# A change to a kernel

A Trainium2 kernel in Tile. Each change is traced through the code before it is run; then its result is given, and at the end why.

## The inputs

From the reference program:

~~~python
D_MODEL = 1024
BATCH = 1
SEQ = 256
DEPTH = 2
N_HEADS = 16
HEAD_DIM = D_MODEL // N_HEADS
CONV_WIDTH = 31
D_FF = ((8 * D_MODEL // 3) + 127) // 128 * 128
N_EXPERTS = 8
TOP_K = 2
Q_BLOCK = 128
EPS = 1e-6
N_A_LAYERS = (DEPTH + 1) // 2
N_B_LAYERS = DEPTH - N_A_LAYERS
N_DENSE = (DEPTH + 1) // 2
N_MOE = DEPTH // 2
FORGET_BIAS_MEAN = 2.0
N_MIXERS = 2
N_POOL_LAYERS = (DEPTH + 1) // 2
N_ATTN_LAYERS = DEPTH // 2
POOL_WINDOWS = (2, 4, 8, 16)
N_POOL_GROUPS = len(POOL_WINDOWS)
POOL_GC = D_MODEL // N_POOL_GROUPS
HEAD_DIM_2 = 64
N_HEADS_2 = D_MODEL // HEAD_DIM_2
N_KV_HEADS = 4
N_GROUPS = N_HEADS_2 // N_KV_HEADS
WINDOW = 128
BLOCK = 128
QKV_DIM = (N_HEADS_2 + 2 * N_KV_HEADS) * HEAD_DIM_2
D_FF_2 = 2816
CONV_W = 3
RMS_EPS = 1e-6
_drawn_inputs = setup_inputs
def setup_inputs(seed=0):
    out = dict(first_inputs(seed))
    for name, value in second_inputs(seed + 1).items():
        if name != "x":
            out[name + "_2"] = value
    return out
def setup_inputs(seed=0):
    import zlib
    import numpy as np
    out = dict(_drawn_inputs(seed))
    spreads = {}
    factors = {'pool_b_2': 2.817, 'attn_b_qkv_2': 4.136, 'ffn_conv_b_2': 3.291}
    for name, (base, spread) in spreads.items():
        noise = np.random.default_rng([zlib.crc32(name.encode()), seed]).standard_normal(out[name].shape)
        drawn = base * np.exp(spread * noise) if base else spread * noise
        out[name] = jnp.asarray(drawn.astype(out[name].dtype))
    for name, factor in factors.items():
        out[name] = (out[name] * factor).astype(out[name].dtype)
    return out
~~~

## The kernel

This version passes the check below. Parts that the changes do not touch are left out, as marked.

~~~python
import numpy as np
import concourse.bass as bass
import concourse.tile as tile
from concourse import mybir
F32 = mybir.dt.float32
F32R = mybir.dt.float32r
I32 = mybir.dt.int32
AF = mybir.ActivationFunctionType
ALU = mybir.AluOpType
AX = mybir.AxisListType
PSUM = bass.MemoryType.PSUM
P = 128
S = 256
# ... lines 14 to 21 left out
TAPS = 31
HEAD_SCALE = 0.125
# ... lines 24 to 27 left out
HIGH_BUFS = 4
LOW_BUFS = 3
VECS = ["gm0", "gf0", "gkv", "gm1", "gf1", "gfin", "hm0", "hf0", "hm1", "hf1", "hfin"]
# ... lines 31 to 33 left out
CONST_B = [("pb", 8), ("psc", 8), ("bq", 8), ("bk", 2), ("sink", 16),
# ... lines 35 to 52 left out
def unit_plan():
    u = []
    for p in range(4):
        u.append(("conv", "colm", "conv_w_in", 1024 + 256 * p))
        u.append(("conv", "colm", "conv_w_in", 256 * p))
    for p in range(4):
        u.append(("conv", "row", "conv_w_out", 256 * p))
    def ffn(ph, gate, up, g0, u0, down):
        for p in range(NP_FF):
            u.append((ph, "col", gate, g0 + 256 * p))
            u.append((ph, "col", up, u0 + 256 * p))
            if p > 1:
                u.append((ph, "row", down, 256 * (p - 2)))
        for p in (NP_FF - 2, NP_FF - 1):
            u.append((ph, "row", down, 256 * p))
    ffn("ffn", "gate", "up", 0, 0, "down")
    for p in range(4):
        u.append(("att", "col", "w_kvf", 256 * p))
    for what in ATT1:
        if what[0] == "q":
            u.append(("att", "col", "w_q", 256 * int(what[1])))
        elif what[0] == "v":
            u.append(("att", "half", "w_kvf", (4 * int(what[2]), 1024 + 512 * int(what[1]))))
        elif what[0] == "o" and what[-1] != "+":
            u.append(("att", "row", "w_o", 256 * int(what[1])))
    for e in range(NE):
        for c in range(5):
            for w in ("mgate", "mup"):
                for k0 in (0, 4):
                    u.append(("moe", "half", (w, e), (k0, 512 * c)))
            for r in range(2):
                u.append(("moe", "row", ("mdown", e), 512 * c + 256 * r))
        for k0 in (0, 4):
            u.append(("moe", "both", e, (k0, 2560)))
        u.append(("moe", "row", ("mdown", e), 2560))
    u.append(("pool", "pool", "pool", 0))
    ffn("ffa", "in0", "in0", FF, 0, "out0")
    u.append(("at2", "col", "qkv", 1024))
    for what in ATT2:
        if what[0] == "q":
            u.append(("at2", "colq", "qkv", int(what[1])))
        elif what[0] == "v":
            u.append(("at2", "col", "qkv", 1280))
        elif what[0] == "o" and what[-1] != "+":
            u.append(("at2", "rowq", "o2", int(what[1])))
    ffn("ffb", "in1", "in1", FF, 0, "out1")
    return u
PLAN = unit_plan()
def moe_unit(e, c, part):
    return e * EXP_UNITS + 6 * c + part
def moe_order():
    seq = [(e, c) for e in range(NE) for c in range(6)]
    out = []
    for i, (e, c) in enumerate(seq):
# ... lines 107 to 113 left out
BAND = -1
def consumption(phases):
    order = []
    base = {}
    for i, (ph, *_r) in enumerate(PLAN):
        base.setdefault(ph, i)
    for ph in ("conv", "ffn", "att", "moe", "pool", "ffa", "at2", "ffb"):
        if ph not in phases:
            continue
        idx = [i for i, r in enumerate(PLAN) if r[0] == ph]
        if ph == "moe":
            order += [base["moe"] + k for k in moe_order()]
        elif ph == "pool":
            order += [BAND] + idx
        else:
            order += idx
    return order, base
def pack_weights(I):
# ... lines 132 to 143 left out
    ws = np.empty((len(PLAN), P, 2048), np.float32)
    cols = np.concatenate([np.arange(64 * h, 64 * h + 64) for h in QPERM])
    for i, (_ph, kind, name, a) in enumerate(PLAN):
# ... lines 147 to 151 left out
        if kind == "both":
            k0, n0 = a
            for j, w in enumerate((src["mgate", name], src["mup", name])):
# ... lines 155 to 198 left out
def pack_consts(I):
# ... lines 200 to 207 left out
    c.update({
        "gm0": vec(I["mix_norm"][0]), "gf0": vec(I["ffn_norm"][0]), "gkv": vec(I["kv_norm"]),
        "gm1": vec(I["mix_norm"][1]), "gf1": vec(I["ffn_norm"][1]), "gfin": vec(I["final_norm"]),
# ... lines 211 to 216 left out
        "pb": vec(I["pool_b_2"][0]), "psc": vec(I["pool_scale_2"][0]),
# ... lines 218 to 227 left out
    a = np.concatenate([c[n] for n, _ in CONST_A], axis=1)
    b = np.concatenate([c[n] for n, _ in CONST_B], axis=1)
    late = np.concatenate([c[n] for n, _ in CONST_C] + [c["hrow"]], axis=1)
    return np.ascontiguousarray(a), np.ascontiguousarray(b), np.ascontiguousarray(late)
def pack(I):
    I = {k: np.asarray(v) for k, v in I.items()}
    ca, cb, cc = pack_consts(I)
    x = np.ascontiguousarray(I["x"][0].reshape(S, NT, P).transpose(2, 1, 0))
    return {"xt": x, "band": band_constants(), "ca": ca, "cb": cb, "cc": cc, "ws": pack_weights(I)}
class Stream:
    def __init__(self, nc, pools, ws, band, order, native):
        self.nc, self.ws, self.band, self.order, self.native = nc, ws, band, order, native
        self.rawp, self.hp, self.lp = pools
# ... lines 241 to 246 stand in the diff
            return
        t = room
        if t is None:
            t = self.rawp.tile([P, 2048], F32, name="raw")
        else:
            self.beyond.add(i)
        if self.order[i] < 0:
            self.nc.sync.dma_start(out=t[:, 0:BANDS[4]], in_=self.band)
        else:
            self.nc.sync.dma_start(out=t, in_=self.ws[self.order[i]])
        self.raw[i] = t
        self.nload += 1
    def load_halves(self, between):
        for i in range(2):
            self.raw[i] = self.rawp.tile([P, 2048], F32, name="raw")
        for m in range(2):
            for i in range(2):
                w = slice(1024 * m, 1024 * m + 1024)
                self.nc.sync.dma_start(out=self.raw[i][:, w], in_=self.ws[self.order[i], :, w])
# ... lines 266 to 268 left out
    def fill(self):
        while self.nload < len(self.order):
# ... lines 271 to 273 left out
                self.load(self.spare.pop(0))
            else:
                break
    def lend(self, tiles):
        self.spare, self.lent = list(tiles), True
        self.fill()
# ... lines 280 to 301 stand in the diff
            self.nl += 1
        self.fill()
    def cur(self, ahead=0):
        i = self.pos + ahead
        return (self.raw[i], None) if i in self.native else (self.hi[i], self.lo[i])
    def adv(self):
        i = self.pos
        if i in self.native:
            self.raw.pop(i)
        else:
            self.hi.pop(i)
            self.lo.pop(i)
        self.pos += 1
# ... lines 315 to 324 left out
class Builder:
    def __init__(self, tc, A, phases, ctx):
# ... lines 327 to 331 left out
        self.hp = ep(tc.tile_pool(name="hp", bufs=HIGH_BUFS))
        self.lp = ep(tc.tile_pool(name="lp", bufs=LOW_BUFS))
        self.b8 = ep(tc.tile_pool(name="b8", bufs=6))
        self.wk = ep(tc.tile_pool(name="wk", bufs=2))
        self.sm = ep(tc.tile_pool(name="sm", bufs=3))
# ... lines 337 to 340 left out
        self.ca = self.cp.tile([P, NA], F32, name="ca")
        self.cb = self.cp.tile([P, NB], F32, name="cb")
        nv = 8 * len(VECS)
        nc.sync.dma_start(out=self.ca[:, 0:nv], in_=A["ca"][:, 0:nv])
        for b in range(2):
            nc.sync.dma_start(out=self.x[:, 4 * b:4 * b + 4, :], in_=A["xt"][:, 4 * b:4 * b + 4, :])
# ... lines 347 to 352 stand in the diff
        self.ident = self.c("ident")
        self.one = self.c("one")
        self.identr = self.cp.tile([P, P], F32R, name="identr")
        self.cmaskr = self.cp.tile([P, P], F32R, name="cmaskr")
        self.dummy = self.cp.tile([P, 1], F32, name="dummy")
        nc.gpsimd.memset(self.dummy, 0.0)
# ... lines 359 to 361 left out
    def c(self, name, i=0, n=None):
        if name in OFF_A:
            t, (o, w) = self.ca, OFF_A[name]
        elif name in OFF_C:
            t, (o, w) = self.cc, OFF_C[name]
        else:
            t, (o, w) = self.cb, OFF_B[name]
        if n is None:
            return t[:, o:o + w]
        return t[:, o + i:o + i + n]
    def big(self, dt, name):
        return self.b8.tile([P, 2048], dt, name=name, tag="b8")
# ... lines 374 to 381 left out
    def unit_B(self, tag, xs):
        H, L = self.st.cur()
        ps = self.bank(tag)
        for m in range(2):
            o = ps[:, m * S:(m + 1) * S]
            for k in range(NT):
                w = slice(k * 256 + m * P, k * 256 + m * P + P)
                a = slice(k * S, (k + 1) * S)
                if L is None:
# ... lines 391 to 394 left out
    def acc_new(self):
        return [self.bank("acc") for _ in range(4)]
    def unit_down(self, acc, acts, first, last, tiles=range(NT)):
        units = [self.st.cur(i) for i in range(len(acts))]
        for j in tiles:
            o = acc[j // 2][:, (j % 2) * S:(j % 2 + 1) * S]
            for i, (xh, xl) in enumerate(acts):
                H, L = units[i]
                for m in range(2):
                    w = slice(m * 1024 + j * P, m * 1024 + j * P + P)
                    a = slice(m * S, (m + 1) * S)
                    self.mm3(o, H[:, w], L[:, w], xh[:, a], xl[:, a],
                             first and i == 0 and m == 0 and j % 2 == 0, last and i == len(acts) - 1 and m == 1)
    def unit_down_rows(self, acc, acts, last, ts=range(2)):
        units = [self.st.cur(i) for i in range(len(acts))]
        for t in ts:
            for q in range(2):
                for i, (xh, xl) in enumerate(acts):
                    H, L = units[i]
                    for m in range(2):
                        a = slice(m * S + t * P, m * S + t * P + P)
                        w = slice(m * 1024 + q * 512, m * 1024 + q * 512 + 512)
                        self.mm3(acc[2 * t + q], xh[:, a], xl[:, a], H[:, w], L[:, w], False,
# ... lines 418 to 423 left out
    def parts(self):
        t = self.wk.tile([P, 1024], F32R, name="parts", tag="y4", bufs=3)
        return t[:, 0:512], t[:, 512:1024]
    def split(self, src, h, l):
        self.nc.scalar.activation(out=h, in_=src, func=AF.Copy)
        self.nc.vector.tensor_tensor(out=l, in0=src, in1=h.bitcast(F32), op=ALU.subtract)
    def rows(self, t, b):
        return t[:, b * 512:(b + 1) * 512]
    def x2(self, b):
        return self.x[:, 2 * b:2 * b + 2, :].rearrange("p a s -> p (a s)")
# ... lines 434 to 444 left out
    def plus(self, t, u):
        self.nc.vector.tensor_tensor(out=t, in0=t, in1=u, op=ALU.add)
        return t
    def fold(self, t):
        return self.plus(t[:, 0:S], t[:, S:2 * S])
    def rstd(self, ss):
        v = self.sm.tile([P, 2], F32, name="v")
        self.nc.vector.tensor_scalar(v, ss, 1.0 / D, EPS, op0=ALU.mult, op1=ALU.add)
# ... lines 453 to 455 left out
    def rsqrt(self, v, n=2):
# ... lines 457 to 460 left out
        nc.vector.tensor_scalar(y.bitcast(I32), yi, -1, 0x5F3759DF, op0=ALU.mult, op1=ALU.add)
        for _ in range(3):
# ... lines 463 to 471 left out
    def newton(self, v, y, n):
# ... lines 473 to 478 left out
        nc.vector.scalar_tensor_tensor(y2, b, 1.5, y, op0=ALU.add, op1=ALU.mult)
# ... lines 480 to 482 left out
    def bcast_mm(self, r, tag):
        ps = self.bank(tag)
        for t in range(2):
            self.mm(ps[:, t * P:(t + 1) * P], r[:, t:t + 1].to_broadcast([P, P]), self.ident, True, True)
        return ps
    def bcast_out(self, ps, name="rb"):
        rb = self.wk.tile([P, S], F32, name=name, tag="rb")
        self.nc.scalar.activation(out=rb, in_=ps[:, :S], func=AF.Copy)
        return rb
    def rb2(self, rb):
        return rb[:, None, :].to_broadcast([P, 2, S])
    def v2(self, t):
        return t.rearrange("p (a s) -> p a s", a=2)
    def square(self, b):
        sq = self.wk.tile([P, 512], F32, name="sq", tag="w1", bufs=4)
        self.nc.scalar.activation(out=sq, in_=self.x2(b), func=AF.Square)
        return sq
    def gained_h(self, b, gain, xs):
        for j in (2 * b, 2 * b + 1):
            self.nc.scalar.activation(out=xs[0][:, j * S:(j + 1) * S], in_=self.x[:, j, :], func=AF.Copy,
                                      scale=self.c(gain, j, 1))
    def gained_l(self, b, gain, xs):
        for j in (2 * b, 2 * b + 1):
            w = slice(j * S, (j + 1) * S)
            self.nc.vector.scalar_tensor_tensor(xs[1][:, w], self.x[:, j, :], self.c(gain, j, 1),
                                                xs[0][:, w].bitcast(F32), op0=ALU.mult, op1=ALU.subtract)
    def added(self, acc, bias=None):
        def upd(b):
            if bias is None:
                self.nc.vector.tensor_tensor(out=self.x2(b), in0=self.x2(b), in1=acc[b], op=ALU.add)
                return
            for j in (2 * b, 2 * b + 1):
                self.nc.vector.scalar_tensor_tensor(
                    self.x[:, j, :], acc[b][:, (j % 2) * S:(j % 2 + 1) * S],
                    self.c(bias, j, 1), self.x[:, j, :], op0=ALU.add, op1=ALU.add)
        return upd
    def residual(self, upd, gain):
        xs = (self.big(F32R, "xh"), self.big(F32R, "xl")) if gain else None
        sqs = []
        for b in range(4):
            if upd is not None:
                upd(b)
# ... lines 525 to 528 left out
            if b > 1:
                self.plus(sqs[0], sqs[b - 1])
            sqs.append(self.square(b))
        if xs:
            self.gained_l(3, gain, xs)
        total = self.fold(self.plus(sqs[0], sqs[3]))
# ... lines 535 to 538 left out
    def conv(self):
        nc, st = self.nc, self.st
        W = TAPS - 1 + S
        xg = self.big(F32, "xg")
        self.table(AF.Sigmoid)
        sqs = []
        for b in range(4):
            sqs.append(self.square(b))
# ... lines 547 to 549 left out
            if b:
                self.plus(sqs[0], sqs[b])
        total = self.fold(sqs[0])
        xr = self.big(F32, "xr")
        cc = self.big(F32, "cc")
        def emit(fs, n=99):
            while fs and n:
# ... lines 557 to 563 left out
        def diag(p, k0):
            dg = self.big(F32, "dg")
            n = min(8, PE_TAPS[p] - k0)
            def one(k):
                for m in range(2):
                    i = m * n + k
                    nc.scalar.activation(out=dg[:, i * P:(i + 1) * P], in_=self.ident, func=AF.Copy,
                                         scale=self.c("cwdw", (2 * p + m) * TAPS + k0 + k, 1))
# ... lines 572 to 585 left out
        def glu(p, gps, aps, up, m):
            w = slice(m * S, (m + 1) * S)
# ... lines 588 to 594 left out
            nc.scalar.activation(out=t, in_=g, func=AF.Sigmoid, bias=self.c("cbin", 8 + 2 * p + m, 1))
            nc.vector.scalar_tensor_tensor(up[:, m * W + TAPS - 1:(m + 1) * W], a, self.c("cbin", 2 * p + m, 1), t,
                                           op0=ALU.add, op1=ALU.mult)
        def tap_act(p, up, i):
            k = PE_TAPS[p] + i
            d = self.rows(cc, p) if i == 0 else self.wk.tile([P, 512], F32, name="pr", tag=("sg", "us")[i % 2])
            for m in range(2):
                w = self.c("cwdw", (2 * p + m) * TAPS + k, 1)
                o, u = d[:, m * S:(m + 1) * S], up[:, m * W + k:m * W + k + S]
                if i == 0:
                    nc.scalar.activation(out=o, in_=u, func=AF.Identity, scale=w, bias=self.c("cbdw", 2 * p + m, 1))
                else:
                    nc.scalar.activation(out=o, in_=u, func=AF.Copy, scale=w)
            if i:
                nc.gpsimd.tensor_tensor(out=self.rows(cc, p), in0=self.rows(cc, p), in1=d, op=ALU.add)
            if i > 2 or p:
                emit(diags, 1)
        def tap(p, up, m, k):
# ... lines 613 to 617 left out
            else:
                nc.vector.scalar_tensor_tensor(o, u, w, o, op0=ALU.mult, op1=ALU.add)
        def taps_add(p, *banks):
            for ps in banks:
                nc.vector.tensor_tensor(out=self.rows(cc, p), in0=self.rows(cc, p), in1=ps, op=ALU.add)
        def padded():
            up = self.wk.tile([P, 2 * W], F32, name="up", tag="w1", bufs=4)
# ... lines 625 to 633 left out
        def centre(b):
            nc.vector.tensor_tensor(out=self.v2(self.rows(cc, b)), in0=self.v2(self.rows(cc, b)),
                                    in1=self.rb2(mub), op=ALU.subtract)
        def squares(b):
            sq[b] = self.wk.tile([P, 512], F32, name="csq", tag="y4", bufs=3)
            nc.scalar.activation(out=sq[b], in_=self.rows(cc, b), func=AF.Square)
# ... lines 640 to 651 left out
        for p in range(4):
            gps, aps = self.bank("g"), self.bank("g")
            ups.append(padded())
            accs.append([self.bank("acc") for _ in range(2)])
            up = ups[p]
            if p == 0:
# ... lines 658 to 664 left out
                for b in range(4):
                    nc.vector.tensor_tensor(out=self.v2(self.rows(xr, b)), in0=self.v2(self.rows(xg, b)),
                                            in1=self.rb2(rb), op=ALU.mult)
# ... lines 668 to 714 left out
        for b in range(3):
            emit(left[1], 1)
            centre(b)
            squares(b)
# ... lines 719 to 722 left out
        for b in (1, 2):
            nc.gpsimd.tensor_tensor(out=sq[0], in0=sq[0], in1=sq[b], op=ALU.add)
        taps_add(3, lps)
        squares(3)
# ... lines 727 to 729 left out
        for col, t in ((0, self.rows(cc, 3)), (4, sq[3])):
            half = self.wk.tile([P, S], F32, name="half", tag="rb")
            nc.vector.tensor_tensor(out=half, in0=t[:, 0:S], in1=t[:, S:2 * S], op=ALU.add)
# ... lines 733 to 739 left out
        nc.vector.tensor_scalar(v, ss[:, 4:8:2], 1.0 / D, EPS, op0=ALU.mult, op1=ALU.add)
        d2 = self.sm.tile([P, 2], F32, name="dmu2")
        nc.vector.scalar_tensor_tensor(d2, d, -1.0, d, op0=ALU.mult, op1=ALU.mult)
        nc.vector.tensor_tensor(out=v, in0=v, in1=d2, op=ALU.add)
# ... lines 744 to 748 left out
        sh, sl = self.big(F32R, "sh"), self.big(F32R, "sl")
        def low(b):
            nc.vector.tensor_tensor(out=self.rows(sl, b), in0=self.rows(cc, b),
                                    in1=self.rows(sh, b).bitcast(F32), op=ALU.subtract)
        for b in range(4):
            w = self.v2(self.rows(cc, b))
            nc.vector.tensor_tensor(out=w, in0=w, in1=self.rb2(rb[:, 0:S]), op=ALU.mult)
            nc.vector.tensor_tensor(out=w, in0=w, in1=self.rb2(drb[:, 0:S]), op=ALU.subtract)
            for j in (2 * b, 2 * b + 1):
                o = cc[:, j * S:(j + 1) * S]
                nc.scalar.activation(out=o, in_=o, func=AF.Silu, scale=self.c("lng", j, 1),
                                     bias=self.c("lnb", j, 1))
# ... lines 761 to 777 left out
    def ffn(self, xs, total, conv=None, rows=None):
        nc, st = self.nc, self.st
# ... lines 780 to 787 left out
        def convolved(ps, tile0, name):
# ... lines 789 to 794 left out
            for m in range(2):
                nc.scalar.activation(out=o[:, m * S:(m + 1) * S], in_=up[:, m * W:m * W + S], func=AF.Identity,
                                     scale=self.c(f"fw{conv}", 3 * (tile0 + m), 1),
                                     bias=self.c(f"fb{conv}", tile0 + m, 1))
# ... lines 799 to 905 left out
    def gates_rows(self, dram, pair):
        t = self.wk.tile([P, 512], F32, name="ck", tag=("us", "sg")[pair % 2])
        src = dram[2 * pair:2 * pair + 2, :].rearrange("h s -> (h s)")[None, :].to_broadcast([P, 512])
        self.nc.gpsimd.dma_start(out=t, in_=src)
        return t
    def att_scores(self, q, qo, kt, ko, g, bias, top, low, sinks=None):
        nc = self.nc
        w = (slice(0, P), slice(P, 384))
        ss, tops, dens = [], {}, {}
        def score(i):
            half = slice(64 * (i % 2), 64 * (i % 2) + 64)
# ... lines 917 to 920 left out
            ss.append(bias(4 * g + i, ps))
        def maxima(i):
            m = tops[i] = self.sm.tile([P, 2], F32, name="mx", bufs=4)
            for t in range(2):
                yield lambda t=t: nc.vector.tensor_reduce(out=m[:, t:t + 1], in_=ss[i][:, w[t]], op=ALU.max, axis=AX.X,
                                                          negate=sinks is None)
            def last():
                nm = m if sinks is None else top(4 * g + i, m)
                dens[i] = self.softmax_exp(ss[i], nm, None if sinks is None else sinks[:, 4 * g + i:4 * g + i + 1])
            yield last
        def quotients(i):
            d, es = dens[i]
            if es is not None:
                yield lambda: nc.vector.tensor_tensor(out=d, in0=d, in1=es, op=ALU.add)
# ... lines 935 to 940 left out
        for i in range(6):
# ... lines 942 to 947 left out
            while a or b:
# ... lines 949 to 953 left out
    def softmax_exp(self, s, nm, sink):
        nc = self.nc
        d = self.sm.tile([P, 2], F32, name="den", bufs=4)
        for t in range(2):
            w = slice(0, P) if t == 0 else slice(P, 384)
            nc.scalar.activation(out=s[:, w], in_=s[:, w], func=AF.Exp, bias=nm[:, t:t + 1],
                                 accum_out=d[:, t:t + 1])
        es = None
        if sink is not None:
            es = self.sm.tile([P, 2], F32, name="es", bufs=4)
            nc.scalar.activation(out=es, in_=nm, func=AF.Exp, bias=sink)
        return d, es
    def att_transpose(self, s, pt, tag):
# ... lines 967 to 971 left out
        nc.scalar.activation(out=pt, in_=ps[:, 0:384], func=AF.Copy)
    def att_values(self, pts, v, vo):
        ps = self.bank("g")
        for i in range(4):
            half = slice(64 * (i % 2), 64 * (i % 2) + 64)
# ... lines 977 to 982 left out
    def att1(self, upd):
        nc, st = self.nc, self.st
# ... lines 985 to 987 left out
        nc.scalar.activation(out=self.identr, in_=self.ident, func=AF.Copy)
        nc.scalar.activation(out=self.cmaskr, in_=self.c("cmask"), func=AF.Copy)
        kv, total = self.residual(upd, "gkv")
        kt = self.big(F32, "kt")
        v = self.big(F32, "v")
        v3 = v.rearrange("p (t n) -> p t n", t=2)
        mx = (self.big(F32R, "mxh"), self.big(F32R, "mxl"))
        pss = []
        for p in range(4):
            pss.append(self.unit_B("g", kv))
# ... lines 998 to 1020 left out
        def v_unit(c, half):
            if half == 0:
                vps[c] = [self.bank("acc") for _ in range(2)]
# ... lines 1024 to 1026 left out
            if half == 1:
                for t in range(2):
                    nc.scalar.activation(out=v3[:, t, 512 * c:512 * c + 512], in_=vps[c][t], func=AF.Copy,
                                         scale=r[:, t:t + 1])
        def q_unit(g, tag):
# ... lines 1032 to 1034 left out
            nc.vector.scalar_tensor_tensor(self.v2(q), self.v2(ps), HEAD_SCALE, self.rb2(rb),
                                           op0=ALU.mult, op1=ALU.mult)
            return q
        def bias(h, ps):
            for c0 in (0, S):
                self.mm(ps[:, c0:c0 + P], self.identr, self.cmaskr, False, True)
            s = self.wk.tile([P, 384], F32, name="s", tag="w1", bufs=4)
            c = ck[h // 2]
            o = (h % 2) * S
            for t in range(2):
                w = slice(0, P) if t == 0 else slice(P, 384)
                nc.vector.scalar_tensor_tensor(s[:, w], ps[:, w], cq[:, 16 * t + h:16 * t + h + 1],
                                               c[:, o:o + P + t * P], op0=ALU.add, op1=ALU.subtract)
            return s
        def scores(g, q, low):
            out = self.att_scores(q, lambda i: (i // 2) * S, kt, lambda i: (2 * g + i // 2) * S, g, bias, None, low)
# ... lines 1051 to 1055 left out
    def att_core(self, order, q_unit, v_unit, scores, values):
        st = self.st
        q, ss, pts, os, acc = {}, {}, {}, {}, None
        for what in order:
# ... lines 1060 to 1064 left out
            elif what[0] == "q":
                q[g] = q_unit(g, "acc" if acc is None else "g")
# ... lines 1067 to 1073 left out
            elif what[0] == "t":
                pts[g] = []
                for i in range(4):
                    if i % 2 == 0:
                        pair = self.wk.tile([P, 768], F32, name="pt", tag="y4", bufs=3)
                    pt = pair[:, 384 * (i % 2):384 * (i % 2) + 384]
                    self.att_transpose(ss[g][i], pt, "acc" if acc is None else "g")
                    pts[g].append(pt)
# ... lines 1082 to 1084 left out
            else:
                if acc is None:
# ... lines 1087 to 1093 left out
    def ahead(self):
        if not self.loaded:
            self.st.lend([self.big(F32, "ahead") for _ in range(2)])
        self.loaded = True
    def router(self, upd, gather_start):
        nc = self.nc
        self.ahead()
        hh, hl = self.big(F32R, "hh"), self.big(F32R, "hl")
        rw = self.sm.tile([P, 64], F32, name="rwg", bufs=1)
        nc.vector.tensor_tensor(out=rw.rearrange("p (j e) -> p j e", j=8),
                                in0=self.c("rw").rearrange("p (j e) -> p j e", j=8),
                                in1=self.c("gf1")[:, :, None].to_broadcast([P, 8, 8]), op=ALU.mult)
# ... lines 1106 to 1109 left out
        for b in range(4):
            q = b // 2
            if upd is not None:
                upd(b)
# ... lines 1114 to 1122 left out
            for t in range(2):
                sq = self.wk.tile([P, 512], F32, name="sq", tag="w1", bufs=4)
# ... lines 1125 to 1133 left out
        nc.vector.tensor_scalar(v, ss[:, 0:2], 1.0 / D, EPS, op0=ALU.mult, op1=ALU.add)
        nc.vector.scalar_tensor_tensor(v, ss[:, 2:4], 1.0 / D, v, op0=ALU.mult, op1=ALU.add)
        r = self.rsqrt(v)
        lg = self.sm.tile([P, 16], F32, name="lg", bufs=1)
        for t in range(2):
            nc.vector.scalar_tensor_tensor(lg[:, 8 * t:8 * t + 8], lps[:, 8 * t:8 * t + 8], r[:, t:t + 1],
                                           self.c("rb"), op0=ALU.mult, op1=ALU.add)
        def rows(q, t):
            return slice(1024 * t + 512 * q, 1024 * t + 512 * q + 512)
        for q in range(2):
            for t in range(2):
                nc.scalar.activation(out=hh[:, rows(q, t)], in_=hps[t, q], func=AF.Copy, scale=r[:, t:t + 1])
        def low(q):
            for t in range(2):
                w = rows(q, t)
                nc.vector.scalar_tensor_tensor(hl[:, w], hps[t, q], r[:, t:t + 1], hh[:, w].bitcast(F32),
                                               op0=ALU.mult, op1=ALU.subtract)
# ... lines 1151 to 1157 left out
        others, own = l3[:, :, None, :].to_broadcast([P, 2, 8, 8]), l3[:, :, :, None].to_broadcast([P, 2, 8, 8])
        nc.vector.tensor_tensor(out=m8(c1), in0=others, in1=own, op=ALU.is_equal)
        nc.vector.tensor_tensor(out=m8(c2), in0=others, in1=own, op=ALU.is_gt)
        nc.vector.tensor_tensor(out=c1, in0=c1, in1=self.c("lt8"), op=ALU.mult)
        nc.vector.tensor_tensor(out=c1, in0=c1, in1=c2, op=ALU.add)
        nc.vector.tensor_reduce(out=rank.rearrange("p (t a) -> p t a", t=2), in_=m8(c1), op=ALU.add, axis=AX.X)
# ... lines 1164 to 1175 left out
        pos = self.sm.tile([P, 16], F32, name="pos", bufs=1)
        nc.vector.tensor_copy(out=pos, in_=pps[:, 0:16])
        gather_start(0, sel, pos)
# ... lines 1179 to 1183 left out
        def gates():
            for t in range(2):
# ... lines 1186 to 1189 left out
                nc.scalar.activation(out=ex, in_=l, func=AF.Exp, bias=nm)
# ... lines 1191 to 1196 left out
        return hh, hl, sel, gate, pos, gates
    def moe(self, upd):
        nc, st = self.nc, self.st
        iota = self.c("iota")
        xg = {}
        def gather_start(p, sel, pos):
            m = self.wk.tile([P, 512], F32R, name="selm", tag="us")
            for t in range(2):
                for i in range(2):
                    e = 8 * t + 2 * p + i
                    nc.vector.tensor_scalar(m[:, t * S + i * P:t * S + i * P + P], iota, pos[:, e:e + 1],
                                            sel[:, e:e + 1], op0=ALU.is_equal, op1=ALU.mult)
            xg[p] = (self.big(F32R, "xgh"), self.big(F32R, "xgl"), m)
# ... lines 1210 to 1217 left out
        def gather_out(p, b, ps):
            h, l, _m = xg[p]
            for jj in range(2):
                j = 2 * b + jj
                w, o, g = slice(j * S, (j + 1) * S), ps[:, jj * S:(jj + 1) * S], self.c("gf1", j, 1)
                nc.scalar.activation(out=h[:, w], in_=o, func=AF.Copy, scale=g)
                nc.vector.scalar_tensor_tensor(l[:, w], o, g, h[:, w].bitcast(F32), op0=ALU.mult, op1=ALU.subtract)
# ... lines 1225 to 1228 left out
        def gates_pos(e):
            sg = self.wk.tile([P, S], F32, name="sgt", tag="w1", bufs=4)
            for t in range(2):
                c = 8 * t + e
                nc.vector.tensor_scalar(sg[:, t * P:(t + 1) * P], iota, pos[:, c:c + 1], gate[:, c:c + 1],
                                        op0=ALU.is_equal, op1=ALU.mult)
            return sg
        def gates_T(sg):
# ... lines 1237 to 1241 left out
            nc.scalar.activation(out=sg, in_=ps[:, :S], func=AF.Copy, accum_out=g)
            nc.vector.tensor_scalar(o, ps[:, :S], 0.0, None, op0=ALU.is_gt)
            return o, g
        def outputs(yps, g):
            h = self.wk.tile([P, 1024], F32R, name="yh", tag="y4", bufs=3)
            ls = []
            for q in range(2):
                w = slice(512 * q, 512 * q + 512)
                l = self.wk.tile([P, 512], F32R, name="yl", tag="w1", bufs=4)
                nc.scalar.activation(out=h[:, w], in_=yps[q], func=AF.Copy, scale=g)
                nc.vector.scalar_tensor_tensor(l, yps[q], g, h[:, w].bitcast(F32), op0=ALU.mult, op1=ALU.subtract)
                ls.append(l)
# ... lines 1254 to 1263 left out
        def scatter(y, selT):
            for b in range(4):
                self.plus(self.x2(b), scatter_mm(y, selT, b))
        def unit_rows(ps, xh, xl, e):
            for u in range(2):
                H, L = st.cur()
                for k in range(4):
                    kk = u * 4 + k
                    a = slice(kk * S + (e % 2) * P, kk * S + (e % 2) * P + P)
                    w = slice(k * 512, (k + 1) * 512)
                    self.mm3(ps, xh[:, a], xl[:, a], H[:, w], L[:, w], kk == 0, kk == NT - 1)
# ... lines 1275 to 1278 left out
        hh, hl, sel, gate, pos, gates = self.router(upd, gather_start)
        for q in range(2):
            ps = [self.bank("acc") for _ in range(2)]
# ... lines 1282 to 1292 left out
        def down(ah, al, e, c, ahead=True):
            nonlocal yps
            if c == 0:
                yps = [self.bank("acc") for _ in range(2)]
            nm = 4 if c < 5 else 2
            for u in range(nm // 2):
                H, L = st.cur()
                for mm in range(2):
                    m = 2 * u + mm
                    a = slice(m * P, (m + 1) * P)
                    first = c == 0 and m == 0
                    last = c == 5 and m == nm - 1
                    for q in range(2):
                        w = slice(mm * 1024 + q * 512, mm * 1024 + q * 512 + 512)
                        self.mm3(yps[q], ah[:, a], al[:, a], H[:, w], L[:, w], first, last)
                if ahead:
# ... lines 1309 to 1314 stand in the diff
            ps = self.bank("acc")
            for m in range(n // P):
                nc.tensor.transpose(ps[:, m * P:(m + 1) * P], a[:, m * P:(m + 1) * P], self.ident)
            h, l = self.parts()
            self.split(ps[:, :n], h[:, :n], l[:, :n])
            return h, l
        sgT = {}
        for i, (e, c) in enumerate(seq):
            n = 512 if c < 5 else 256
            xh, xl, _m = xg[e // 2]
            gps = self.bank("g")
            unit_rows(gps, xh, xl, e)
            g = self.wk.tile([P, 512], F32, name="gs")
            nc.scalar.activation(out=g[:, :n], in_=gps[:, :n], func=AF.Silu)
            if act is not None:
                ah, al = transposed(*act)
            st.h()
            while todo:
# ... lines 1333 to 1340 left out
            if e + 1 < NE:
                if e % 2 == 1:
                    if c == 0:
                        gather_start(e // 2 + 1, sel, pos)
                    if 1 <= c <= 4:
                        gather_step(e // 2 + 1, c - 1)
            if c < 5:
                ups = self.bank("g")
                unit_rows(ups, xh, xl, e)
# ... lines 1350 to 1356 left out
            if act is not None:
                down(ah, al, *seq[i - 1], ahead=i < len(seq) - 1)
            else:
                gates()
                self.pool_begin()
                self.pos2 = self.sm.tile([P, 16], F32, name="pos2", bufs=1)
                nc.vector.tensor_scalar(self.pos2, pos, -float(P), None, op0=ALU.add)
                self.most = nc.values_load(self.cnt[0:1, 8:9], min_val=0, max_val=S)
# ... lines 1365 to 1372 stand in the diff
    def last_scatter(self, mm):
        pss = {}
        def begin(b):
            pss[b] = mm(b)
        def upd(b):
            if b not in pss:
                begin(b)
            self.plus(self.x2(b), pss[b])
        upd.begin = begin
        return upd
    def overflow(self, hh, hl, sel, gate, pos):
        nc, tc, ws = self.nc, self.tc, self.A["ws"]
        iota = self.c("iota")
        pos2 = self.pos2
        ci = self.cnt
        base = self.base["moe"]
        def expert(e):
            m = self.wk.tile([P, S], F32R, name="selm", tag="us")
            sg = self.wk.tile([P, S], F32, name="sgt", tag="w1", bufs=4)
            for t in range(2):
                pc = pos2[:, bass.ds(e + 8 * t, 1)]
                nc.vector.tensor_scalar(m[:, t * P:(t + 1) * P], iota, pc, sel[:, bass.ds(e + 8 * t, 1)],
                                        op0=ALU.is_equal, op1=ALU.mult)
                nc.vector.tensor_scalar(sg[:, t * P:(t + 1) * P], iota, pc, gate[:, bass.ds(e + 8 * t, 1)],
                                        op0=ALU.is_equal, op1=ALU.mult)
            xg = self.wk.tile([P, 1024], F32, name="xg2", tag="y4", bufs=3)
# ... lines 1399 to 1410 left out
                    nc.vector.tensor_scalar(xg[:, j * P:(j + 1) * P], ps[:, i * P:(i + 1) * P],
                                            self.c("gf1", j, 1), None, op0=ALU.mult)
            ps = self.bank("acc")
            for t in range(2):
                nc.tensor.transpose(ps[:, t * P:(t + 1) * P], sg[:, t * P:(t + 1) * P], self.ident)
            sgT = self.wk.tile([P, S], F32, name="sgT", tag="rb")
            nc.vector.tensor_copy(out=sgT, in_=ps[:, :S])
            yps = [self.bank("acc") for _ in range(2)]
            def unit(c, part):
                w = self.big(F32, "ow")
                src = ws[bass.ds(e * EXP_UNITS + (base + 6 * c + part), 1), :, :].rearrange("o p n -> (o p) n")
                nc.sync.dma_start(out=w, in_=src)
                return w
            for c in range(6):
                n = 512 if c < 5 else 256
                res = []
                for which in range(2 if c < 5 else 1):
                    ps = self.bank("g")
                    for u in range(2):
# ... lines 1430 to 1434 left out
                    res.append(ps)
# ... lines 1436 to 1451 left out
            y = self.wk.tile([P, 1024], F32, name="y", tag="y4", bufs=3)
            for q in range(2):
                nc.vector.tensor_copy(out=y[:, 512 * q:512 * q + 512], in_=yps[q])
            for b in range(4):
# ... lines 1456 to 1459 left out
                nc.vector.tensor_tensor(out=self.x2(b), in0=self.x2(b), in1=ps, op=ALU.add)
        with tc.If(self.most > P):
# ... lines 1462 to 1465 left out
    def pool_begin(self):
        nc = self.nc
        self.gg = self.sm.tile([P, 8], F32, name="gg", bufs=1)
        self.og = self.sm.tile([P, 16], F32, name="og", bufs=1)
        self.pbs = self.sm.tile([P, 8], F32, name="pbs", bufs=1)
        nc.vector.tensor_tensor(out=self.gg, in0=self.c("gfin"), in1=self.c("hm0"), op=ALU.mult)
        nc.vector.tensor_tensor(out=self.pbs, in0=self.c("pb"), in1=self.c("psc"), op=ALU.mult)
        og = self.og.rearrange("p (j c) -> p j c", c=2)
        nc.vector.tensor_copy(out=og[:, :, 0], in_=self.one[:, 0:8])
        nc.vector.tensor_tensor(out=og[:, :, 1], in0=self.c("gfin"), in1=self.c("gfin"), op=ALU.mult)
    def pool(self, upd0):
        nc, st = self.nc, self.st
        if not hasattr(self, "gg"):
# ... lines 1479 to 1481 left out
        xh, xl = self.big(F32R, "xh"), self.big(F32R, "xl")
        ss = self.bank("acc")
        zps, sqs = [], []
        def squares(b):
            for m in range(2):
                j = 2 * b + m
                for t in range(2):
                    self.mm(ss[:, 2 * t:2 * t + 2], sqs[b][:, m * S + t * P:m * S + t * P + P],
                            self.og[:, 2 * j:2 * j + 2], j + t == 0, j == NT - 1)
        def mixed(b):
            ps = self.bank("g")
            for t in range(2):
                for k in range(2):
                    a = slice((2 * b + k) * S + t * P, (2 * b + k) * S + t * P + P)
# ... lines 1496 to 1539 stand in the diff
            ps = self.bank("acc")
            c, n = BANDS[b], P + (2 << b)
            for m in range(2):
                f = 2 * b * S + m * P
                self.mm(ps[:, m * S:m * S + n], z[:, f:f + P], band[:, c:c + n], m == 0, False)
                self.mm(ps[:, m * S + P:(m + 1) * S], z[:, f + S:f + S + P], band[:, c + n:c + n + P], False, True)
# ... lines 1546 to 1569 stand in the diff
        nc, st = self.nc, self.st
        self.cc = self.big(F32, "cc")
        nc.sync.dma_start(out=self.cc[:, 0:NC], in_=self.A["cc"][:, 0:NC])
        xs, total = self.residual(upd, "hm1")
        kt = self.big(F32, "kt")
        v = self.big(F32, "v")
# ... lines 1576 to 1583 left out
        def bcast():
            rb.append(self.bcast(r))
            self.scaled_rows(ps, kt[:, 0:512], rb[0])
            for m in range(2):
                o = kt[:, m * S:(m + 1) * S]
                nc.scalar.activation(out=o, in_=o, func=AF.Identity, bias=self.c("bk", m, 1))
        def v_unit():
# ... lines 1591 to 1594 left out
            for t in range(2):
                nc.vector.scalar_tensor_tensor(v3[:, t, :], ps[:, t * S:(t + 1) * S], r[:, t:t + 1], self.c("bv"),
                                               op0=ALU.mult, op1=ALU.add)
        def q_unit(u, tag):
# ... lines 1599 to 1604 left out
            for m in range(2):
                o = q[:, m * S:(m + 1) * S]
                nc.scalar.activation(out=o, in_=o, func=AF.Identity, bias=bq8[:, 2 * u + m:2 * u + m + 1],
                                     scale=HEAD_SCALE)
# ... lines 1609 to 1611 left out
        def bias(i, ps):
            h = QPERM[i]
            slope = 2.0 ** (-8.0 / 16 * (h + 1))
            s = self.wk.tile([P, 384], F32, name="s", tag="w1", bufs=4)
            nc.vector.scalar_tensor_tensor(s, dist, -slope, ps[:, 0:384], op0=ALU.mult, op1=ALU.add)
# ... lines 1617 to 1621 left out
        return self.att_core(ATT2, q_unit, v_unit, lambda g, q, low: self.att_scores(
            q, lambda i: (i // 2) * S, kt, lambda i: (g // 2) * S, g, bias, top, low, sinks),
            lambda g: (v3, lambda i: (2 * (g // 2) + i % 2) * 64))
    def final_begin(self):
        self.hrow = self.big(F32, "hrow")
        self.nc.gpsimd.dma_start(out=self.hrow[:, 0:D], in_=self.A["cc"][:, NC:NC + D])
    def final(self, t, acc):
# ... lines 1629 to 1632 left out
        for q in range(2):
            sq = self.wk.tile([P, 512], F32, name="sq", tag="w1", bufs=4)
            nc.scalar.activation(out=sq, in_=acc[q], func=AF.Square, accum_out=ss[:, q:q + 1])
        v = self.sm.tile([P, 2], F32, name="v")
        nc.vector.tensor_scalar(v, ss[:, 0:1].to_broadcast([P, 2]), 1.0 / D, EPS, op0=ALU.mult, op1=ALU.add)
        nc.vector.scalar_tensor_tensor(v, ss[:, 1:2].to_broadcast([P, 2]), 1.0 / D, v, op0=ALU.mult, op1=ALU.add)
# ... lines 1639 to 1644 left out
    def run(self):
        st, ph = self.st, self.phases
# ... lines 1647 to 1649 left out
        upd = None
        if "conv" in ph:
            upd = self.added(self.conv(), "cbo")
        if "ffn" in ph:
            upd = self.added(self.ffn(*self.residual(upd, "gf0")))
        if "att" in ph:
            upd = self.added(self.att1(upd))
        if "moe" in ph:
            upd = self.moe(upd)
        if "pool" in ph:
            upd = self.pool(upd)
        if "ffa" in ph:
            upd = self.added(self.ffn(*self.residual(upd, "hf0"), 0))
        if "at2" in ph:
            upd = self.added(self.att2(upd))
        if "ffb" in ph:
            parts = self.residual(upd, "hf1")
# ... lines 1667 to 1669 left out
        if upd is not None:
            for b in range(4):
                upd(b)
# ... lines 1673 to 1686 left out
~~~

## The check

Each version is built for the chip and then run in the instruction-level simulator with its race detector on. The run must end, and the outputs must be finite and agree with the reference within bounds. A version can fail by a data race, a semaphore race, a deadlock, NaN or inf, wrong values, a read of memory that it has not written, or a refusal by the build. The simulator fills memory that was never written with NaN and refuses most reads of bytes that still belong to an earlier tile. Tile gives a tile its slot at its first write; tiles of one tag take their slots in the order in which the code first writes them, while other ready work may be reordered; a deadlock over slots is found when the kernel is built.

## Change 1, to the kernel above

~~~diff
--- before.py
+++ after.py
@@ -241,6 +241,7 @@
         self.raw, self.hi, self.lo = {}, {}, {}
         self.nload = self.nh = self.nl = self.pos = 0
         self.beyond, self.spare, self.lent = set(), [], False
+        self.rooms, self.over = {}, 0
     def load(self, room=None):
         i = self.nload
         if i >= len(self.order):
@@ -280,22 +281,24 @@
     def back(self):
         self.spare, self.lent = [], False
     def h(self, most=9):
-        while most and self.nh < min(len(self.order), self.pos + HIGH_BUFS):
+        while most and self.nh < min(len(self.order), self.pos + HIGH_BUFS + self.over):
             i = self.nh
             if i not in self.native:
                 if i not in self.raw:
                     break
                 most -= 1
-                self.hi[i] = self.hp.tile([P, 2048], F32R, name="wh")
+                own = self.rooms.get(i)
+                self.hi[i] = own() if own else self.hp.tile([P, 2048], F32R, name="wh")
                 self.nc.scalar.activation(out=self.hi[i], in_=self.raw[i], func=AF.Copy)
             self.nh += 1
     def l(self, most=9):
-        while most and self.nl < min(self.nh, self.pos + LOW_BUFS):
+        while most and self.nl < min(self.nh, self.pos + LOW_BUFS + self.over):
             i = self.nl
             if i not in self.native:
                 most -= 1
                 raw = self.raw.pop(i)
-                t = self.lo[i] = self.lp.tile([P, 2048], F32R, name="wl")
+                own = self.rooms.get(i)
+                t = self.lo[i] = own() if own else self.lp.tile([P, 2048], F32R, name="wl")
                 self.nc.vector.tensor_tensor(out=t, in0=raw, in1=self.hi[i].bitcast(F32), op=ALU.subtract)
                 if self.lent and i in self.beyond:
                     self.spare.append(raw)
@@ -347,6 +350,9 @@
         order, self.base = consumption(phases)
         native = {i for i, o in enumerate(order) if o == BAND or PLAN[o][2] == "conv_w_in"}
         self.st = Stream(nc, (self.rawp, self.hp, self.lp), A["ws"], A["band"], order, native)
+        for i, o in enumerate(order):
+            if o != BAND and PLAN[o][1] == "pool":
+                self.st.rooms[i] = lambda: self.big(F32R, "pw")
         self.st.load_halves(lambda: nc.sync.dma_start(out=self.ca[:, nv:NA], in_=A["ca"][:, nv:NA]))
         self.st.fill()
         nc.sync.dma_start(out=self.cb, in_=A["cb"])
@@ -1309,6 +1315,10 @@
                     st.done()
                 else:
                     st.adv()
+                    if u == 0 and c < 5:
+                        st.over = 1
+                        st.h(1)
+                        st.l(1)
             if c == 5:
                 todo.append((outputs(yps, sgT[e][1]), sgT[e][0]))
         def transposed(a, n):
@@ -1365,8 +1375,8 @@
             act = (a, n)
         ah, al = transposed(*act)
         st.h(1)
+        st.l(1)
         down(ah, al, *seq[-1], ahead=False)
-        st.l(1)
         self.overflow(hh, hl, sel, gate, pos)
         y, w = todo.pop()
         return self.last_scatter(lambda b: scatter_mm(y, w, b))
@@ -1496,44 +1506,46 @@
                     w = slice((2 * b + k) * 256, (2 * b + k) * 256 + 256)
                     self.mm3(ps[:, t * S:(t + 1) * S], xh[:, a], xl[:, a], H[:, w], L[:, w], k == 0, k == 1)
             zps.append(ps)
+        def lows(b):
+            for j in (2 * b, 2 * b + 1):
+                w = slice(j * S, (j + 1) * S)
+                nc.vector.scalar_tensor_tensor(xl[:, w], self.x[:, j, :], self.gg[:, j:j + 1],
+                                               xh[:, w].bitcast(F32), op0=ALU.mult, op1=ALU.subtract)
+        st.over = 2
+        if upd0 is not None:
+            for i in range(3):
+                upd0.begin(i)
+        for b in range(4):
+            if upd0 is not None:
+                upd0(b)
+            for j in (2 * b, 2 * b + 1):
+                nc.scalar.activation(out=xh[:, j * S:(j + 1) * S], in_=self.x[:, j, :], func=AF.Copy,
+                                     scale=self.gg[:, j:j + 1])
+            sqs.append(self.square(b))
+            if b:
+                lows(b - 1)
+            squares(b)
+            if b == 0 and upd0 is not None:
+                upd0.begin(3)
+            if b == 1:
+                mixed(0)
+        lows(3)
         st.h(1)
-        for b in range(5):
-            if b < 4:
-                if upd0 is not None:
-                    for i in ((0, 1, 2), (), (3,), ())[b]:
-                        upd0.begin(i)
-                    upd0(b)
-                sqs.append(self.square(b))
-                for j in (2 * b, 2 * b + 1):
-                    nc.scalar.activation(out=xh[:, j * S:(j + 1) * S], in_=self.x[:, j, :], func=AF.Copy,
-                                         scale=self.gg[:, j:j + 1])
-            if b == 3:
-                st.l(1)
-            if b:
-                for j in (2 * b - 2, 2 * b - 1):
-                    w = slice(j * S, (j + 1) * S)
-                    nc.vector.scalar_tensor_tensor(xl[:, w], self.x[:, j, :], self.gg[:, j:j + 1],
-                                                   xh[:, w].bitcast(F32), op0=ALU.mult, op1=ALU.subtract)
-                for j in (2 * b - 2, 2 * b - 1):
-                    nc.scalar.activation(out=self.x[:, j, :], in_=self.x[:, j, :], func=AF.Copy,
-                                         scale=self.c("gfin", j, 1))
-                squares(b - 1)
-                if b < 4:
-                    mixed(b - 1)
-        st.h(1)
+        st.l(1)
         v = self.sm.tile([P, 4], F32, name="vv")
         nc.vector.tensor_scalar(v[:, 0:2], ss[:, 0:4:2], 1.0 / D, EPS, op0=ALU.mult, op1=ALU.add)
         nc.vector.tensor_scalar(v[:, 2:4], ss[:, 1:4:2], 1.0 / D, None, op0=ALU.mult)
         nc.vector.scalar_tensor_tensor(v[:, 2:4], v[:, 0:2], EPS, v[:, 2:4], op0=ALU.mult, op1=ALU.add)
         r = self.rsqrt(v, 4)
-        mixed(3)
+        for b in (1, 2, 3):
+            mixed(b)
         z = self.big(F32, "z")
         outs = []
         rps = self.bcast_mm(r, "acc")
         for b in range(4):
             for t in range(2):
                 o, i = z[:, (2 * b + t) * S:(2 * b + t + 1) * S], zps[b][:, t * S:(t + 1) * S]
-                if b == 2:
+                if t:
                     nc.vector.tensor_scalar(o, i, r[:, 2 + t:3 + t], None, op0=ALU.mult)
                 else:
                     nc.scalar.activation(out=o, in_=i, func=AF.Copy, scale=r[:, 2 + t:3 + t])
@@ -1546,24 +1558,28 @@
             outs.append(ps)
             if b == 1:
                 rb1 = self.bcast_out(rps)
+        st.over = 0
         st.adv()
         st.adv()
-        def normed(b):
-            w = self.x[:, 2 * b:2 * b + 2, :]
-            engine = nc.vector if b < 2 else nc.gpsimd
-            engine.tensor_tensor(out=w, in0=w, in1=self.rb2(rb1), op=ALU.mult)
-            for j in (2 * b, 2 * b + 1):
-                w, p = self.x[:, j, :], self.pbs[:, j:j + 1]
-                if b < 2:
-                    nc.vector.tensor_scalar(w, w, p, None, op0=ALU.add)
-                else:
-                    nc.gpsimd.tensor_tensor(out=w, in0=w, in1=p.to_broadcast([P, S]), op=ALU.add)
-        def upd(b):
+        mix = {}
+        def mixer(b):
+            mix[b] = self.wk.tile([P, 512], F32, name="mix", tag="w1", bufs=4)
             for m in range(2):
                 j = 2 * b + m
-                nc.vector.scalar_tensor_tensor(self.x[:, j, :], outs[b][:, m * S:(m + 1) * S],
-                                               self.c("psc", j, 1), self.x[:, j, :], op0=ALU.mult, op1=ALU.add)
-        for b in range(4):
+                nc.scalar.activation(out=mix[b][:, m * S:(m + 1) * S], in_=outs[b][:, m * S:(m + 1) * S],
+                                     func=AF.Identity, scale=self.c("psc", j, 1), bias=self.pbs[:, j:j + 1])
+        def normed(b):
+            for j in (2 * b, 2 * b + 1):
+                nc.vector.scalar_tensor_tensor(self.x[:, j, :], self.x[:, j, :], self.c("gfin", j, 1), rb1,
+                                               op0=ALU.mult, op1=ALU.mult)
+        def upd(b):
+            if b < 3:
+                mixer(b + 1)
+            self.plus(self.x2(b), mix[b])
+            if b < 2:
+                normed(b + 2)
+        mixer(0)
+        for b in range(2):
             normed(b)
         return upd
     def att2(self, upd):
~~~

### Trace

1. The hunks in order.
- `Stream.__init__`: adds `rooms` and `over`.
- `h`, `l`: both windows widen by `over`. A unit listed in `rooms` takes its high and low tiles from `own()`.
- Builder: the pool unit's room is `self.big(F32R, "pw")`, tag "b8", 6 slots.
- `down`: in the `ahead=False` branch, at `u == 0 and c < 5`, sets `over = 1` and calls `h(1)`, `l(1)`.
- End of `moe`: `st.l(1)` moves ahead of the last `down`.
- `pool` front: new `lows`, `over = 2`, new loop order. `mixed(1)` and `mixed(2)` move after `rsqrt`, the in-place gfin scaling of x goes, and `st.l(1)` follows `st.h(1)`. Banks "acc" and "g", tag "w1".
- z evacuation: the engine is chosen by `t`.
- `pool` tail: `over = 0`, new `mix` tiles in "w1" (4 slots), `normed` and `upd` rewritten, the GpSimd work removed.

2. Stream positions at the end of `moe`. Let M be the index of BAND in `order`. The pool unit is M+1 and ffa begins at M+2. `ahead=False` is passed for the in-loop call at i = 47, which runs `down(seq[46])`, and for the final call. `gates()` runs at i = 0 only, and `seq` covers 8 × 6 pairs, so seq[46] = (7,4) and seq[47] = (7,5).
In consumption order the tail is both, both, down(7,4) twice, down(7,5). The down(7,4) units are M-3 and M-2, and down(7,5) is M-1. The printed part of `moe_order` is cut, but this order follows from the calls in the loop.

3. The new calls at (7,4), u = 0. After `st.adv()`, pos = M-2 and over = 1.
- High limit: M-2+4+1 = M+3. Without `over` it was at most M+1 at pos = M-3, so the earlier `st.h()` reached at most nh = M+1. `h(1)` now converts M+1, the pool unit, into a "b8" tile, provided its raw tile is loaded.
- Low limit: min(nh, M-2+3+1 = M+2). The body of `done` is left out. The earlier limit at pos = M-3 was M, so nl ≤ M. With nl = M, `l(1)` steps over native BAND without spending `most` and makes the low of M+1.
- If nl was M-1, this call makes the low of M-1. The moved `st.l(1)` at pos = M-1 (limit M+3) then makes the low of M+1.
Either way the pool unit has H and L before `pool`.

4. Do `hp` and `lp` overfill? At pos = M-1, over = 1, `h(1)` makes the high of M+2 and `l(1)` at most the low of M+2. The live highs in `hp` are M-1 and M+2, with M-2 draining: within 4 slots. The lows in `lp` are M-2, M-1, M+2: 3 of 3, and M-2's readers are already issued.
In `pool`, pos = M and over = 2, so the limits are M+6 and M+5. One `h(1)` and one `l(1)` add M+3. BAND and M+1 use neither pool, so the widened window of two matches exactly. After `over = 0` and two `adv`, pos = M+2 and the limits are again M+6 and M+5.

5. Does the removed `st.l(1)` at b == 3 leave L undefined for `mixed(0)`? The old `mixed(0)` ran at b = 1, before that call, so L was already fetched in the left-out lines 1479 to 1481. By step 3, `lo[M+1]` exists by then in the new order as well.

6. "b8" slots at the moment the two "pw" tiles are first written. `hh` and `hl` stay live, because `overflow(hh, hl, ...)` reads them later. `xg[3]` holds two tiles, last read by the unit matmuls of (7,5), which precede `down(7,4)` in the code. `xg[2]` was last read at expert 5. The two "ahead" tiles are raw rooms. The call to `back()` is left out, but `hh, hl` plus two xg pairs already fill 6 slots during gathers, so the lent tiles are gone by then. The count is hh, hl, xgh3, xgl3, pw, pw = 6, which fits.

7. "b8" across `overflow`. The If block allocates "ow" tiles with `self.big(F32, "ow")`. Live across it are hh, hl (read inside) and the two pw tiles (read after). That leaves 2 slots once xg[3] is released. The `for u in range(2)` loop feeds one accumulation from one unit at a time, and each "ow" is freed by its own matmuls. Lines 1430 to 1451 are left out. The printed part shows no third "ow" needed at once. This is the tightest point of the change.

8. "b8" in `pool`. hh and hl are released after `overflow`. Then pw, pw, xh, xl and z make 5 tiles. `mixed(3)` frees the first four, so the following `residual` finds room for its xh and xl.

9. "acc" banks. `acc_new` takes 4, so the tag holds at least 4 banks. First writes come in this order: pss0, pss1, pss2, then ss at `squares(0)`, then pss3 at `begin(3)`. `upd0(0)` reads pss0 before `begin(3)`, so pss3 has a slot. rps, outs0 and outs1 follow once the pss banks and ss are read. `bcast_out(rps)` at b == 1 frees rps, which leaves room for outs0 to outs3. The four `zps` in "g" are all written before z is evacuated. The old code also held zps0 to zps2 until `r`, and r depends on ss only.

10. The `ss` group. `j + t == 0` starts only the first matmul, and no other group writes that bank. The order of `squares(b)` is unchanged. `sqs[b]` is written before `squares(b)` reads it.

11. z evacuation. ScalarE now reads columns 0:256 of `zps[b]` and VectorE reads columns 256:512 of the same bank. The Trainium skill, "PSUM — Partial Sum Buffer", states that two engines on one bank and quadrant collide even when both only read, at disjoint columns. Both reads are on one tile, and Tile serializes a same-bank pair of two engines within a tensor. `gather_out` uses the same kind of ordering.

12. Values. Old: x ← x·gfin, then ·rb1, +pbs, +outs·psc. New: `normed` gives (x·gfin)·rb1, `mixer` gives outs·psc + pbs, and `plus` adds them. The sums agree.
Order per block: normed(0) and normed(1) run first, upd(0) runs normed(2), upd(1) runs normed(3). Each comes before its own `plus`. `lows(b-1)` and `lows(3)` read x before any scaling, and `mixed(0)` follows `lows(0)`. `squares` reads the unscaled x, as before.

13. "w1" slots. The scatter's second `yl` tile lives until `begin(3)`. sq0 takes another slot and is read by `squares(0)` just before. After that the sq tiles rotate freely.
In the next `residual` the sequence is mix0, mix1, sq0, mix2, sq1, mix3, sq2, sq3. sq0 stays live as the running sum. mix0 is freed at upd(0). When mix3 is written the live tiles are sq0, sq1, mix2, mix3 = 4, and `plus` then frees mix2 and sq1. It fits.

14. Operand legality. `mixer` has a PSUM input, an SBUF output, and [P,1] scale and bias. `normed` has two SBUF inputs, both starting at partition 0. `pbs` and `gg` are written in `pool_begin`. `rb1` is in tag "rb" with 2 slots and is last read at upd(1).

15. No fault follows from the printed lines. The riskiest new access is the pair of "pw" tiles held across the If, which leaves two "b8" slots for "ow". The one-unit-at-a-time `for u in range(2)` loop closes it as far as printed. A slot deadlock at build is the remaining risk. The forecast is a pass.

Verdict before the run: it passes the check (chance of passing: 66 in 100).

### Result

The version deadlocked.

~~~text
DeadlockException: Deadlock detected!
Tile ow_10656 (needed by I-10571, BassTileConditionalBlock from kernel.py::1471) is waiting for a slot of tag 'b8' of pool 'b8' (bufs=6); only 4 of that tag's slots are held (by hh_4476, hl_4477, pw_10522, pw_10524), but this control-flow block can't start until as many are free as its body uses.
If the tiles on a line above must be live at the same time, raise bufs= for their tag or give some of them another tag.
  line 1699, in kernel: with _tile.TileContext(nc) as tc:
~~~

## Trying a fix

The message says that the block of `overflow`, which writes `ow_10656`, cannot start: `hh_4476`, `hl_4477`, `pw_10522` and `pw_10524` hold four of the six "b8" slots, and the two free ones are fewer than its body uses. Step 7 took two to be enough. The kernel above held only `hh` and `hl` there and built, so four free slots are enough. The `rooms` loop with `self.big(F32R, "pw")` sets this off: `h(1)` and `l(1)` write both tiles before the If, and `mixed` reads them after it. With `unit` left as it is, the repair has to leave four slots free. Without a room the pool unit takes one `hp` and one `lp` slot, as before the change, and its early conversion stays. Native BAND takes neither, so a widening of one fits, but `over = 2` no longer does.

~~~diff
--- before.py
+++ after.py
@@ -351,7 +351,4 @@
         native = {i for i, o in enumerate(order) if o == BAND or PLAN[o][2] == "conv_w_in"}
         self.st = Stream(nc, (self.rawp, self.hp, self.lp), A["ws"], A["band"], order, native)
-        for i, o in enumerate(order):
-            if o != BAND and PLAN[o][1] == "pool":
-                self.st.rooms[i] = lambda: self.big(F32R, "pw")
         self.st.load_halves(lambda: nc.sync.dma_start(out=self.ca[:, nv:NA], in_=A["ca"][:, nv:NA]))
         self.st.fill()
@@ -1512,5 +1509,5 @@
                 nc.vector.scalar_tensor_tensor(xl[:, w], self.x[:, j, :], self.gg[:, j:j + 1],
                                                xh[:, w].bitcast(F32), op0=ALU.mult, op1=ALU.subtract)
-        st.over = 2
+        st.over = 1
         if upd0 is not None:
             for i in range(3):
~~~

Only `hh` and `hl` stay in "b8" across the If, as in the passing kernel. With M the index of BAND, the high window at M-2 holds M-2, M-1, M+1, M+2: four `hp` slots. The low windows hold M-2, M-1, M+1, then M-1, M+1, M+2, and in `pool` M+1 to M+3: three `lp` slots each time. What remains is a second fault in the rewritten `pool` order or tail, or in left-out stream lines. Chance of passing: 80 in 100.

The patched version passed the check.

The pass confirms that the build gets past the If with the pool unit in `hp` and `lp`; the patched version was not run on a chip. The patch cures the fault for the check and keeps the early conversion, but gives up the separate rooms and the wider window. It still widens both windows by one. No run tested `over = 1` alone. Four free slots is the number that both passing builds had. `unit` in `overflow` is another place to mend: it could reuse a fixed pair of tiles, if the left-out lines 1430 to 1451 never need more than two at once.

## Why change 1 failed

The deciding rule, as the message puts it: this control-flow block can't start until as many of the tag's slots are free as its body uses. Before the change nothing of the pool unit was in "b8", since its high and low tiles came from `hp` and `lp`. That left up to four slots for the fresh tile that each `unit` call makes.

On a chip. The build stops while the instructions are being ordered, so no program exists and nothing reaches a chip.

The trace in hindsight. Step 7 reached the place and counted it correctly: 2 slots free at the If. Its remark that each "ow" is freed by its own matmuls concerns the dataflow. The false step was the conclusion drawn from it, that the block can start on what remains and rotate its tiles through it, as straight-line code does. The block is scheduled as one unit, so its entry depends on the slots its body uses.

The printed code showed the exposure. `self.big(F32, "ow")` stands inside `unit`, a fresh tile per call under `for c in range(6)`, and the change cuts the free slots at the If from at most 4 to 2. That the body uses more than two is known from the message; lines 1430 to 1451 are left out.

Step 15 closed the risk with `for u in range(2)`, which does not bound the block's demand. The failing build stopped at the If. The patched version passed with the `mix` tiles still in "w1", so step 13's conclusion that they fit holds.

To carry over. When a change keeps more tiles of a tag live across a `tc.If` block, compare the slots left free at the block's entry with the slots of that tag its body uses. Do not assume that fresh tiles in the body rotate through whatever remains; keep the added tiles in another tag, or bound the body's demand with a fixed set of tiles.
